# A change to a kernel

A Trainium2 kernel in raw Bass. Each change is traced through the code before it is run; then its result is given, and at the end why.

## The inputs

From the reference program:

~~~python
D_MODEL = 1024
BATCH = 1
SEQ = 256
DEPTH = 1
MIX_WIDTH = 512
N_BRANCH = 4
MLA_HEADS = 8
QK_NOPE = 64
QK_ROPE = 32
V_HEAD = 64
Q_LORA = 384
KV_LORA = 256
ROPE_THETA = 10000.0
Q_BLOCK = 128
POOL_WINDOWS = (2, 4, 8, 16)
POOL_GROUP = MIX_WIDTH // 4
SSD_HEADS = 8
SSD_HEADDIM = 64
SSD_GROUPS = 2
SSD_STATE = 64
SSD_CHUNK = 128
CONV_WIDTH = 4
SSD_XBC = SSD_HEADS * SSD_HEADDIM + 2 * SSD_GROUPS * SSD_STATE
LRU_BLOCKS = 8
LRU_BLOCK = MIX_WIDTH // LRU_BLOCKS
LRU_C = 8.0
D_FF = 4 * D_MODEL
PLE_DIM = 256
EPS = 1e-6
SPLIT_SIZES = (Q_LORA, KV_LORA, QK_ROPE,
               MIX_WIDTH,
               MIX_WIDTH, SSD_XBC, SSD_HEADS,
               MIX_WIDTH, MIX_WIDTH,
               N_BRANCH * D_MODEL)
IN_COLS = sum(SPLIT_SIZES)
DEPTH_2 = 2
HEAD_DIM = 64
N_HEADS = D_MODEL // HEAD_DIM
ATTN_WIDTH = N_HEADS * HEAD_DIM
ATTN_SCALE = HEAD_DIM ** -0.5
N_MIXERS = 4
ROW_CHUNK = 128
REL_BUCKETS = 32
REL_MAX_DIST = 2048
SB_CLIP = 60.0
NSA_KV_HEADS = 4
def setup_inputs(seed=0):
    out = dict(first_inputs(seed))
    for name, value in second_inputs(seed + 1).items():
        if name != "x":
            out[name + "_2"] = value
    return out
def setup_inputs(seed=0):
    import zlib
    import numpy as np
    out = dict(_drawn_inputs(seed))
    spreads = {}
    factors = {'q_norm': 8.0,
     'kv_norm': 2.879,
     'lru_b_a': 60.42,
     'lru_b_i': 30.833,
     'g_ple': 4.548,
     'rel_table_2': 6.982,
     'ln2_g_2': 8.77,
     'ln2_b_2': 11.67,
     'ssd_conv_b': 4.332}
    for name, (base, spread) in spreads.items():
        noise = np.random.default_rng([zlib.crc32(name.encode()), seed]).standard_normal(out[name].shape)
        drawn = base * np.exp(spread * noise) if base else spread * noise
        out[name] = jnp.asarray(drawn.astype(out[name].dtype))
    for name, factor in factors.items():
        out[name] = (out[name] * factor).astype(out[name].dtype)
    return out
~~~

## The kernel

This version passes the check below. Parts that the changes do not touch are left out, as marked.

~~~python
from contextlib import ExitStack
import numpy as np
import concourse.bass as bass
from concourse import mybir
F32 = mybir.dt.float32
BF16 = mybir.dt.bfloat16
F16 = mybir.dt.float16
I32 = mybir.dt.int32
ALU = mybir.AluOpType
ACT = mybir.ActivationFunctionType
AX = mybir.AxisListType
P = 128
S = 256
T = S // P
D = 1024
KD = D // P
# ... lines 17 to 27 left out
NE = 16
# ... lines 29 to 36 left out
W_POW, A_POW = 2.0 ** 8, 2.0 ** 3
SUM_POW = W_POW * A_POW
# ... lines 39 to 43 left out
FF0, DIL0, DOUT0, MOE0, SBI0, SBO0, MOE1 = 24, 43, 61, 63, 87, 93, 95
# ... lines 45 to 58 stand in the diff
    return sum(by_slots(i) for i in range(j))
# ... lines 60 to 85 left out
PARAM_ROWS = (("g_mix", 8), ("q_norm", 3), ("kv_norm", 2), ("pool_scale", 4), ("ssd_conv_w", 24),
# ... lines 87 to 96 left out
def constants():
# ... lines 98 to 101 left out
    tri = (i[:, None] <= i[None, :]).astype(f)
    ones = np.ones((P, P), f)
# ... lines 104 to 117 left out
    logf = (np.log(np.maximum(n, 1).astype(f) / f(16)) / f(np.log(2048 / 16))).astype(f)
    large = np.minimum(16 + (logf * f(16)).astype(np.int32), 31)
    bucket = np.where(n < 16, n, large)
    onehot = (np.arange(32)[:, None] == bucket[None, :]).astype(f)
    d = 128 + i[:, None] - np.arange(S)[None, :]
# ... lines 123 to 130 stand in the diff
    ctx = ExitStack()
    with ctx:
        sems = {}
        def sig(name):
            if name not in sems:
                sems[name] = ctx.enter_context(nc.semaphore(name))
            return sems[name]
        def sb(name, shape, dt=F32):
            return ctx.enter_context(nc.sbuf_tensor(name, shape, dt))
        w_ring = sb("w_ring", [P, RING, HALF])
        w_hi = sb("w_hi", [P, HIS, HALF // 2])
        x_tok = sb("x_tok", [P, T, D])
        x_norm = sb("x_norm", [P, T, D])
# ... lines 144 to 150 stand in the diff
        lru_w = sb("lru_w", [P, 2, KM, P])
        pool_w = sb("pool_w", [P, KM, P])
        ARENA = 24640
        arena = sb("arena", [P, ARENA])
        ps = ctx.enter_context(nc.psum_tensor("ps", [P, 8, 512], F32))
        ident, count = mats[:, 0, :], mats[:, 1, :]
        tri3 = mats[:, 2:5, :].rearrange("p a b -> p (a b)")
# ... lines 158 to 164 stand in the diff
            assert at[0] <= ARENA, at[0]
            return arena[:, at[0] - n:at[0]]
        gates = take(T * 4 * D).rearrange("p (t n) -> p t n", t=T)
# ... lines 168 to 185 left out
        half = lambda v: v.bitcast(F16)
# ... lines 187 to 221 left out
        mx = stats[:, 60:62]
# ... lines 223 to 229 stand in the diff
        mx8 = sb("mx8", [P, 8])
        ms_part = sb("ms_part", [P, 2, T])
        pos_f = sb("pos_f", [P, T])
        zero16 = sb("zero16", [P, 512], BF16)
        den = sb("den", [P, 16])
# ... lines 235 to 289 left out
        hT_hi, hT_lo = (half(take(S * DE // P)).rearrange("p (b n) -> p b n", b=2) for _ in range(2))
        score = take(T * NE)
        r_v, r_rank, r_cmp, r_sel, r_gate = (take(T * NE) for _ in range(5))
        r_gs = take(8)
# ... lines 294 to 311 stand in the diff
        for e in "ADAADDAD" + "A" * 8:
            _n[e] += 1
            EVAC.append((sig("out_by_act" if e == "A" else "out_by_dve"), _n[e]))
# ... lines 315 to 327 left out
        def _(sp):
# ... lines 329 to 341 left out
            def latent(n):
                for h in (2 * n, 2 * n + 1):
                    k = slice(4 * (h % 2), 4 * (h % 2) + 4)
                    dst = place(h)
                    sp.dma_start(dst[:, :, 0:288], w_in[:, k, C_KV:C_KV + 288]).then_inc(sig(f"w_landed{h % RING}"), 16)
                    sp.dma_start(dst[:, :, 288:296], w_in[:, k, C_DT:C_DT + 8]).then_inc(sig(f"w_landed{h % RING}"), 16)
# ... lines 348 to 352 left out
            sp.dma_start(crow[:, :], a["c_rows"]).then_inc(sig("ld_rows"), 16)
            sp.dma_start(brow[:, :], bcast(a["p_brow"], 24 + NE)).then_inc(sig("ld_rows"), 16)
# ... lines 355 to 377 left out
            sp.dma_start(x_tok[:, :, :], a["x"].rearrange("o (t p) d -> (o p) t d", p=P)).then_inc(sig("ld_x"), 16)
# ... lines 379 to 415 left out
            def gb(m):
                layer, name = m // 2, ("ln1", "ln2")[m % 2]
                sp.wait_ge(sig("x_full"), m + 1)
                if m == 0:
                    sp.wait_ge(sig("dil_pv"), KD)
                sp.dma_start(ln_gb[:, 0, :], bcast(a[name + "_g_2"], D, layer * D)).then_inc(sig("ld_gb"), 16)
                sp.dma_start(ln_gb[:, 1, :], bcast(a[name + "_b_2"], D, layer * D)).then_inc(sig("ld_gb"), 16)
            def experts(layer, n0, gains=None):
# ... lines 424 to 432 stand in the diff
                        place_free(h)
                        dst = place(h).rearrange("p (o k) n -> p o k n", o=1)
                        for c, w in ((slice(0, DE), wg), (slice(DE, 2 * DE), wu)):
                            sp.dma_start(dst[:, :, :, c], w[:, expert(j, b), 4 * i:4 * i + 4, :])\
                                .then_inc(sig(f"w_landed{h % RING}"), 16)
                def down(j, b):
                    h = 2 * n0 + EXPERT_AT["down", j, b]
                    place_free(h)
# ... lines 441 to 456 stand in the diff
                    gate_up(j, 1)
                    down(j, 0)
                down(NE // 2 - 1, 1)
# ... lines 460 to 473 left out
            for i in range(2 * T):
                t, c = i // 2, slice(512 * (i % 2), 512 * (i % 2) + 512)
                sp.wait_ge(sig("out_ready"), i + 1)
                sp.dma_start(out[0, t * P:(t + 1) * P, c], x_tok[:, t, c]).then_inc(sig("stored"), 16)
            sp.wait_ge(sig("stored"), 16 * 2 * T)
        @block.gpsimd
        def _(pool):
# ... lines 481 to 521 left out
            for m in range(4):
                rsqrt_tiles(6 + m)
                if m < 3:
                    pool.wait_ge(sig("ld_gb"), 16 + 32 * (m + 1))
                    pool.wait_ge(sig(("moe_hT", "qkv_out", "moe_hT")[m]), (2, 22, NE + 2)[m])
# ... lines 527 to 531 left out
        def _(pe):
# ... lines 533 to 596 left out
            def gemm_T(n, bank, chunks, between=None):
                for b in range(2):
                    w_h, w_l = weights(2 * n + b)
                    for c in range(chunks):
                        o, cols = (c % 2) * S, slice(c * P, (c + 1) * P)
                        for k in range(4):
                            kk = 4 * b + k
                            for i, (v, u) in enumerate(((w_h, 0), (w_h, S), (w_l, 0))):
                                ins = pe.matmul(ps[:, bank + c // 2, o:o + S], v[:, k, cols], act16[:, kk, u:u + S],
                                                start=(kk + i + c % 2 == 0), stop=(kk == KD - 1 and i == 2),
                                                skip_group_check=True)
# ... lines 608 to 827 left out
            def split_T(n, aT, bank, ready, later=0):
                for b in range(2):
                    ready(b)
                    w_h, w_l = weights(2 * n + b, later)
                    for c in range(4):
                        for k in range(4):
                            kk = 4 * b + k
                            cols = slice(c * P, (c + 1) * P)
                            pe.matmul(ps[:, bank + c, :], w_h[:, k, cols], aT[:, kk, :], start=(kk == 0), stop=False,
                                      skip_group_check=True)
# ... lines 838 to 981 left out
            def dil_o_ready(t, b):
                pe.wait_ge(sig("dil_lo"), KD // 2 * (b + 1))
            gemm_tiles(DOUT0, (0, 2), dil_o_ready, mid={(1, 0, 1): lambda: turn_tile(5, 0)})
            def experts(layer, n0, turn):
# ... lines 986 to 995 left out
                def gate_up(j, b, t, made=False, part=(0, 1)):
                    for i in part:
                        h = 2 * n0 + EXPERT_AT["up", j, b, i]
                        w_h, w_l = operands(h) if made else weights(h)
                        for k in range(4):
                            ins = products(4 + 2 * b + t, aT_hi, aT_lo, 4 * i + k, slice(t * P, (t + 1) * P), w_h, w_l, k)
# ... lines 1002 to 1011 stand in the diff
                        ins.then_inc(sig("w_used"), 1)
                def turn_h(b, j):
                    pe.wait_ge(sig("moe_h"), NE * layer + 1 + b + j * 2)
# ... lines 1015 to 1019 left out
                def turn_few(b, j):
                    pe.wait_ge(sig("moe_h"), NE * layer + 1 + b + j * 2)
# ... lines 1022 to 1024 left out
                def spread_h(b, j):
                    pe.wait_ge(sig("moe_h"), NE * layer + 1 + b + j * 2)
                    for f in range(2):
                        ins = pe.matmul(ps[:, 4 + b, f * S:(f + 1) * S], h_tok[:, b, 0, f * P:(f + 1) * P],
                                        tok_of, start=True, stop=True)
                    ins.then_inc(sig("moe_hT_pe"), 1)
# ... lines 1031 to 1037 stand in the diff
                        for m, (u, v) in enumerate(((hT_hi, w_h), (hT_hi, w_l), (hT_lo, w_h))):
                            for h in range(2):
                                ins = pe.matmul(ps[:, 6 + h, :], u[:, b, c], v[:, f, h * 512:(h + 1) * 512],
                                                start=(b + f + m == 0), stop=(b == 1 and f == 1 and m == 2),
# ... lines 1042 to 1052 stand in the diff
                    pe.wait_ge(sig("moe_hT"), NE * layer + 1 + b + j * 2)
                    w_h, w_l = weights(2 * n0 + EXPERT_AT["down", j, b])
                    for t in tiles:
                        for f in range(2):
                            c = slice(f * S + t * P, f * S + (t + 1) * P)
                            for u, v in ((hT_hi, w_h), (hT_hi, w_l), (hT_lo, w_h)):
                                for h in range(2):
                                    ins = pe.matmul(ps[:, 2 * t + h, :], u[:, b, c], v[:, f, h * 512:(h + 1) * 512],
                                                    start=False, stop=(last and f == 1 and u is hT_lo),
                                                    skip_group_check=True)
                    if last and t == 0:
                        ins.then_inc(sig("first_tile"), 1)
# ... lines 1065 to 1099 stand in the diff
                        gate_up_few(j, 1)
                        if by_slots(j - 1):
# ... lines 1102 to 1121 stand in the diff
                        turn(1, j)
                        down(1, j, (0,))
                        down(0, j, (1,))
# ... lines 1125 to 1131 stand in the diff
                    put(0, j)
                    turn(1, j)
# ... lines 1134 to 1147 stand in the diff
                pe.wait_ge(sig("ld_router"), 16)
                router(0)
                pe.wait_ge(sig("xp_act"), 4 * turn + 4)
                pe.wait_ge(sig("xp_dve"), 4 * turn + 4)
# ... lines 1152 to 1160 stand in the diff
                    pair(j)
# ... lines 1162 to 1174 left out
            def sb_r(m):
# ... lines 1176 to 1178 left out
                for j in range(2):
                    pe.matmul(ps[:, 4 + j, 0:384], low, sb_l[m][:, j, :], start=True, stop=False,
                              skip_group_check=True)
                    ins = pe.matmul(ps[:, 4 + j, P:S], ones, sb_l[m][:, j, S:384], start=False, stop=True,
                                    skip_group_check=True)
# ... lines 1184 to 1200 left out
            def sb_o_ready(t, b):
                pe.wait_ge(sig("sb_lo"), KD // 2 * (b + 1))
            gemm_tiles(SBO0, (0, 2), sb_o_ready, mid={(1, 0, 1): lambda: turn_tile(7, 0)})
            experts(1, MOE1, 7)
        def turned_tile(eng, copy, i, t, half, done, norm):
            eng.wait_ge(sig("xp_pe"), KD * i + 4 * t + 2 * half + 2)
# ... lines 1207 to 1213 left out
        def _(act):
            def copy(dst, src, scale=1.0, bias=None):
                if bias is not None:
                    return act.activation(dst, src, ACT.Identity, scale=scale, bias=bias)
                return act.activation(dst, src, ACT.Copy, scale=scale)
            def hi(h, used=0, turns=0):
# ... lines 1220 to 1223 left out
                copy(hi16(h)[:, 0:kn * c], w_ring[:, h % RING, 0:kn * c], W_POW).then_inc(sig("w_hi"), 1)
# ... lines 1225 to 1236 left out
            def tile_high(i, t, gains):
                for b in range(2):
                    src = ps[:, TURN_BANKS[i][t] + b, :].rearrange("p (k s) -> p k s", k=4)
                    dst = act16[:, 4 * b:4 * b + 4, t * P:(t + 1) * P]
                    act.wait_ge(sig("xp_pe"), KD * i + 4 * t + 2 * b + 2)
# ... lines 1242 to 1422 left out
            def ple_gate(dst, src):
                act.activation(dst, src, ACT.Sigmoid, scale=1.0 / SUM_POW).then_inc(sig("ple_gate"), 1)
# ... lines 1425 to 1456 left out
            def dil_back(m, i):
# ... lines 1458 to 1460 left out
                copy(e, ps[:, 5 + i % 2, 0:384]).then_inc(sig("dil_eT_act"), 1)
            def dil_spread(m):
# ... lines 1463 to 1465 left out
                copy(dil_o, ps[:, 7, S:2 * S]).then_inc(sig("dil_rc"), 1)
            def dil_high(m):
                act.wait_ge(sig("dil_o"), m + 1)
                copy(act16[:, m, 0:S], dil_o, A_POW).then_inc(sig("dil_hi"), 1)
# ... lines 1470 to 1475 left out
            def experts(layer, n0, turn):
# ... lines 1477 to 1479 left out
                def next_split(h, j):
                    if j < NE // 2 - 1:
                        split(h, j)
                    elif layer == 0 and h < 8:
                        hi(2 * SBI0 + h - 6)
                def tile_rounded(t):
# ... lines 1486 to 1488 left out
                    copy(aT_hi[:, :, t * P:(t + 1) * P], rowsT[:, :, t * P:(t + 1) * P], A_POW).then_inc(sig("aT_hi"), 1)
# ... lines 1490 to 1496 left out
                act.activation(score, ps[:, 5, 0:T * NE], ACT.Exp, scale=-1.0).then_inc(sig("router_exp"), 1)
# ... lines 1498 to 1505 left out
                def h_high(b, j):
                    act.wait_ge(sig("moe_hT_pe"), NE * layer + 1 + b + j * 2)
                    n, bank = S if by_slots(j) else 2 * S, 4 + (b if few(j) else 2 * b)
                    copy(hT_hi[:, b, 0:n], ps[:, bank, 0:n]).then_inc(sig("moe_hT_hi"), 1)
                def y_high(j):
# ... lines 1511 to 1550 stand in the diff
            experts(0, MOE0, 5)
            for t in range(T):
                turned_tile(act, copy, 6, t, 0, "xp_act", 1)
                act.wait_ge(sig("xp_dve"), 4 * 6 + 2 * t + 2)
                act.drain()
                copy(sbq16[:, :, t * P:(t + 1) * P], actT[:, :, t * P:(t + 1) * P], A_POW).then_inc(sig("aT_hi"), 1)
# ... lines 1557 to 1564 left out
            def sb_high(m):
                act.wait_ge(sig("sb_pv"), m + 1)
                copy(act16[:, m, 0:S], ps[:, 6 + m % 2, 0:S], A_POW).then_inc(sig("sb_hi"), 1)
# ... lines 1568 to 1585 left out
        def _(dve):
# ... lines 1587 to 1610 left out
            def tile_low(i, t, gains):
                for b in range(2):
                    src = ps[:, TURN_BANKS[i][t] + b, :].rearrange("p (k s) -> p k s", k=4)
                    rows = act16[:, 4 * b:4 * b + 4, :]
# ... lines 1615 to 2166 left out
            def rank_of_four(v, rank, tmp, init):
                dve.tensor_copy(rank, init)
                dve.drain()
                for s in (1, 2, 3):
                    c = tmp[:, :, 0:4 - s]
                    dve.tensor_tensor(c, v[:, :, 0:4 - s], v[:, :, s:4], ALU.is_ge)
                    dve.drain()
                    dve.tensor_tensor(rank[:, :, s:4], rank[:, :, s:4], c, ALU.add)
                    dve.drain()
                    dve.tensor_tensor(rank[:, :, 0:4 - s], rank[:, :, 0:4 - s], c, ALU.subtract)
                    dve.drain()
            def experts(layer, n0, turn):
# ... lines 2179 to 2181 left out
                def tile_rest(t):
                    c = slice(t * P, (t + 1) * P)
                    dve.wait_ge(sig("aT_hi"), 4 * layer + t + 1)
                    dve.scalar_tensor_tensor(out=aT_lo[:, :, c], in0=rowsT[:, :, c], scalar=A_POW, in1=aT_hi[:, :, c],
                                             op0=ALU.mult, op1=ALU.subtract).then_inc(sig("aT_lo"), 1)
# ... lines 2187 to 2210 left out
                g4 = lambda v: v.rearrange("p (g e) -> p g e", e=4)
# ... lines 2212 to 2219 left out
                rank_of_four(g4(r_v), g4(r_rank), g4(r_cmp), rank0)
                dve.tensor_scalar(r_sel, r_rank, 2.0, None, ALU.is_lt)
                dve.drain()
                dve.tensor_tensor(r_cmp, r_sel, r_v, ALU.mult)
                dve.drain()
# ... lines 2225 to 2231 stand in the diff
                dve.tensor_tensor(r_sel, r_sel, score, ALU.mult)
                dve.drain()
                dve.tensor_reduce(r_den[:, 0:T], tg(r_sel), AX.X, ALU.add)
# ... lines 2235 to 2241 left out
                def next_split(h, j):
                    if j < NE // 2 - 1:
# ... lines 2244 to 2301 stand in the diff
                def h_low(b, j):
                    dve.wait_ge(sig("moe_hT_hi"), NE * layer + 1 + b + j * 2)
                    n, bank = S if by_slots(j) else 2 * S, 4 + (b if few(j) else 2 * b)
# ... lines 2305 to 2329 stand in the diff
                    if j == 0:
                        route()
# ... lines 2332 to 2346 stand in the diff
                if 6 * j + r < 3 * NE:
# ... lines 2348 to 2388 left out
            def sb_rest(m):
                dve.wait_ge(sig("sb_r"), m + 1)
                dve.tensor_tensor(sb_z[m], sb_z[m], ps[:, 4:6, 0:384], ALU.subtract).then_inc(sig("sb_d"), 1)
            def sb_low(m):
                dve.wait_ge(sig("sb_hi"), m + 1)
                dve.scalar_tensor_tensor(out=act16[:, m, S:2 * S], in0=ps[:, 6 + m % 2, 0:S], scalar=A_POW,
                                         in1=act16[:, m, 0:S], op0=ALU.mult, op1=ALU.subtract).then_inc(sig("sb_lo"), 1)
# ... lines 2396 to 2413 left out
def kernel(**inputs):
# ... lines 2415 to 2419 left out
    rows = [np.asarray(inputs[n]).reshape(-1, P) for n, _ in PARAM_ROWS]
# ... lines 2421 to 2433 left out
~~~

## The check

Each version is built for the chip and then run in the instruction-level simulator with its race detector on. The run must end, and the outputs must be finite and agree with the reference within bounds. A version can fail by a data race, a semaphore race, a deadlock, NaN or inf, wrong values, a read of memory that it has not written, or a refusal by the build. The simulator fills memory that was never written with NaN and refuses most reads of bytes that still belong to an earlier tile. The race detector takes semaphore waits and drains, with what follows from them, as order. Queue order serves between TensorE's matmuls and transposes, except in the row-tile case below; on another engine it does not order a compute instruction's write after an earlier compute instruction's read, whatever the distance. It also counts as data races, when nothing orders them, two engines on one PSUM bank and 32-partition quadrant, reads included; two matmuls from different row tiles of one tiling mode into one bank and quadrant; and two Pool instructions in which different Q7 cores both read or both write the same 16 partitions, the cores being counted from each operand's start partition. A wait on an engine's compute instruction covers its earlier compute instructions. Most reads of SBUF or PSUM bytes last written under another tensor's name are refused, padding included.

## Change 1, to the kernel above

~~~diff
--- before.py
+++ after.py
@@ -45,14 +45,19 @@
 SLOTS = MOE1 + 24
 def in_experts(n):
     return MOE0 <= n < SBI0 or MOE1 <= n < SLOTS
-GROUP_RANK = (0, 0, 2, 1, 2, 1, 3, 3)
-GROUP_PAIR = (0, 1, 0, 0, 1, 1, 0, 1)
-FIRST_FEW = 2
-ROUTE_PE = {"counts": 1, "tokens": 2, "rows": 3, "gates": 7}
-ROUTE_ACT = {"tokens": 1, "rows": 2}
-ROUTE_DVE = {"groups": 1, "slots": 2, "rows": 3}
+PAIR_GROUP = "0TXYAYZZ"
+PAIR_HALF = (0, 1, 1, 0, 0, 1, 0, 1)
+SLOT_GROUPS = "XYZ"
+GROUP_NAMES = "TAXYZ"
+GROUP_TABLE = ((0, 4, 8, 12), (4, 4, 8, 12), (4, 0, 0, 0), (8, 8, 4, 4), (12, 12, 12, 8))
+GATHERS = 1
+GATHER_BANKS = (5, 4, 7, 6, 7, 6)
+ROUTE_PE = {"counts": 1, "tokens": 2, "rows": (3, 4, 5, 7, 8, 9), "gates": 6}
+ROUTE_DVE = {"best": 1, "groups": 2, "slots": 3, "tokens": 4, "rows": 5}
 def few(j):
-    return GROUP_RANK[j] >= 2
+    return PAIR_GROUP[j] in SLOT_GROUPS
+def block_of(j):
+    return SLOT_GROUPS.index(PAIR_GROUP[j])
 def by_slots(j):
     return few(j) and j < 7
 def slot_pairs(j):
@@ -123,8 +128,14 @@
     rel = np.stack([(d >= 0) & (d <= 128), (d >= 0) & (d % 4 == 0), (d >= 0) & (d % 16 == 0)], 1)
     relmask = np.where(rel, f(0), f(NEG)).astype(f)
     inv = (f(1) / (f(10000.0) ** (np.arange(0, ROPE, 2).astype(f) / f(ROPE)))).astype(f)
-    rank0 = np.tile(np.array([3, 2, 1, 0], f), 8)
-    rows = np.concatenate([inv, rank0]).reshape(1, 48).repeat(P, 0).astype(f)
+    rank0 = np.array([3, 2, 1, 0], f)
+    table = [np.array(r) for r in GROUP_TABLE]
+    others = [["T" if g == t else SLOT_GROUPS[g - (g > t)] for g in range(4)] for t in range(4)]
+    table += [np.array([-4096 if others[t][g] == "T" else P * SLOT_GROUPS.index(others[t][g]) - 1 for t in range(4)])
+              for g in range(4)]
+    table += [np.array([float(g == max(t, 1)) for t in range(4)]) for g in range(4)]
+    rows = np.concatenate([inv, rank0] + table).reshape(1, 72).repeat(P, 0)
+    rows = np.concatenate([rows] + [i[:, None] + P * c for c in range(3)], axis=1).astype(f)
     return {"c_mats": mats, "c_band": band.astype(f), "c_onehot": onehot,
             "c_relmask": relmask.reshape(P, 3 * S), "c_rows": rows}
 def build(nc, a, out):
@@ -144,7 +155,7 @@
         actT = sb("actT", [P, KD, S])
         ln_gb = sb("ln_gb", [P, 2, D])
         mats = sb("mats", [P, 10, P])
-        crow = sb("crow", [P, 48])
+        crow = sb("crow", [P, 75])
         brow = sb("brow", [P, 24 + NE])
         pcol = sb("pcol", [P, NCOL])
         stats = sb("stats", [P, 64])
@@ -158,7 +169,8 @@
         tri, ones = mats[:, 2, :], mats[:, 3, :]
         sb_top = mats[:, 5:8, :].rearrange("p a b -> p (a b)").unsqueeze(1).broadcast_to([P, 2, 384])
         low, cmask = mats[:, 8, :], mats[:, 9, :]
-        inv_freq, rank0 = crow[:, 0:16], crow[:, 16:48].rearrange("p (g e) -> p g e", e=4)
+        inv_freq, rank0 = crow[:, 0:16], crow[:, 16:20].unsqueeze(1).broadcast_to([P, 8, 4])
+        group_table, slot_at = crow[:, 20:72].rearrange("p (r g) -> p r g", g=4), crow[:, 72:75]
         at = [0]
         def take(n):
             at[0] += n
@@ -223,7 +235,7 @@
         p_tok = u_om[:, 0:T * DE].rearrange("p (t n) -> p t n", t=T)
         pT = hilo(u_om[:, T * DE:2 * T * DE])
         pos_i = sb("pos_i", [P, T], I32)
-        group_at = sb("group_at", [P, 3], I32)
+        group_at = sb("group_at", [P, 5], I32)
         router_w = sb("router_w", [P, KD, NE])
         bn_part = sb("bn_part", [P, T, 2, 6])
         bn_mv = sb("bn_mv", [P, T, 2])
@@ -294,18 +306,19 @@
         r_gr = take(8)
         r_best = take(8)
         r_den = take(4)
-        r_n, r_rk, r_off, r_mask = (take(4) for _ in range(4))
-        r_eq, r_base = take(12), take(3)
+        r_cnt, r_n, r_top, r_prod, r_tab = take(12), take(4), take(4), take(52), take(13)
+        r_max = take(1)
         r_pos = take(T * 4)
         r_slot = take(T)
-        r_gate1, r_own, r_few = (take(T * 4) for _ in range(3))
-        slot_of = take(T * S).rearrange("p (t s) -> p t s", t=T)
+        r_gate_t, r_gate_a, r_own = (take(T * 4) for _ in range(3))
+        r_few = take(3 * 4)
+        slot_of = take(T * 3 * P).rearrange("p (t s) -> p t s", t=T)
         tok_of = take(S)
-        tok16 = half(take(S)).rearrange("p (c s) -> p c s", c=2)
+        tok16 = half(take(3 * S // 2)).rearrange("p (c s) -> p c s", c=3)
         y_hi, y_lo = (half(take(D // 2)) for _ in range(2))
-        u_xg = take(KD * S)
-        xg_hi, xg_lo = (half(u).rearrange("p (k s) -> p k s", k=KD) for u in (u_xg[:, 0:KD * S // 2], u_xg[:, KD * S // 2:]))
-        rowsT = u_xg.rearrange("p (k s) -> p k s", k=KD)
+        u_xg = take(KD * 3 * P)
+        xg_hi, xg_lo = (half(u).rearrange("p (k s) -> p k s", k=KD) for u in (u_xg[:, 0:KD * 3 * P // 2], u_xg[:, KD * 3 * P // 2:]))
+        rowsT = u_xg[:, 0:KD * S].rearrange("p (k s) -> p k s", k=KD)
         rel_dram = nc.dram_tensor("rel_rows_dram", [H2, 384], F32, kind="Internal").ap()
         block = ctx.enter_context(nc.Block())
         EVAC, _n = [], {"A": 0, "D": 0}
@@ -424,9 +437,12 @@
                 wg = a["exp_w_gate_2"][layer].rearrange("e (k p) n -> p e k n", p=P)
                 wu = a["exp_w_up_2"][layer].rearrange("e (k p) n -> p e k n", p=P)
                 wd = a["exp_w_down_2"][layer].rearrange("e (k p) n -> p e k n", p=P)
-                group = [0]
+                group = {"0": 0}
+                def group_load(name):
+                    c, values = GROUP_NAMES.index(name), GROUP_TABLE[GROUP_NAMES.index(name)]
+                    group[name] = sp.value_load(group_at[0:1, c:c + 1], min_val=min(values), max_val=max(values))
                 def expert(j, b):
-                    return bass.ds(group[GROUP_RANK[j]] + (2 * GROUP_PAIR[j] + b), 1)
+                    return bass.ds(group[PAIR_GROUP[j]] + (2 * PAIR_HALF[j] + b), 1)
                 def gate_up(j, b):
                     for i in range(2):
                         h = 2 * n0 + EXPERT_AT["up", j, b, i]
@@ -441,16 +457,18 @@
                     sp.dma_start(place(h).rearrange("p (o k) n -> p o k n", o=1), wd[:, expert(j, b), :, :])\
                         .then_inc(sig(f"w_landed{h % RING}"), 16)
                 for j in range(NE // 2):
-                    if GROUP_RANK[j] and len(group) == 1:
-                        sp.wait_ge(sig("route_dve"), 6 * layer + ROUTE_DVE["groups"])
-                        for r in range(3):
-                            group.append(sp.value_load(group_at[0:1, r:r + 1], min_val=4, max_val=12))
+                    if j == 2:
+                        for name in "XYAZ":
+                            group_load(name)
                     if few(j):
                         gate_up(j, 0)
                         down(j - 1, 1)
                     else:
                         if j:
                             down(j - 1, 1)
+                        if j == 1:
+                            sp.wait_ge(sig("route_dve"), 10 * layer + ROUTE_DVE["groups"])
+                            group_load("T")
                         gate_up(j, 0)
                     if j == 0 and gains is not None:
                         gb(gains)
@@ -1002,10 +1020,10 @@
                         if t == T - 1:
                             ins.then_inc(sig("w_used"), 1)
                 def gate_up_few(j, b):
-                    c = GROUP_RANK[j] - 2
+                    c = block_of(j)
                     for i in range(2):
-                        if j == FIRST_FEW and b == 0:
-                            pe.wait_ge(sig("route_dve"), 6 * layer + ROUTE_DVE["rows"] + 2 * i + 1)
+                        if b == 0:
+                            pe.wait_ge(sig("route_dve"), 10 * layer + ROUTE_DVE["rows"] + 2 * c + i)
                         w_h, w_l = weights(2 * n0 + EXPERT_AT["up", j, b, i])
                         for k in range(4):
                             ins = products(4 + b, xg_hi, xg_lo, 4 * i + k, slice(c * P, (c + 1) * P), w_h, w_l, k)
@@ -1031,7 +1049,9 @@
                 def down_few(b, j):
                     pe.wait_ge(sig("moe_hT"), NE * layer + 1 + b + j * 2)
                     if b == 0 and slot_pairs(j):
-                        pe.wait_ge(sig("moe_y_lo"), 3 * layer + slot_pairs(j))
+                        pe.wait_ge(sig("moe_y_lo"), 4 * layer + slot_pairs(j))
+                    elif b == 0:
+                        pe.wait_ge(sig("route_dve"), 10 * layer + ROUTE_DVE["rows"] + 5)
                     w_h, w_l = weights(2 * n0 + EXPERT_AT["down", j, b])
                     for f in range(2):
                         c = slice(f * P, (f + 1) * P)
@@ -1042,11 +1062,11 @@
                                                 skip_group_check=True)
                     ins.then_inc(sig("w_used"), 1)
                 def to_tokens(j):
-                    pe.wait_ge(sig("moe_y_lo"), 3 * layer + slot_pairs(j) + 1)
+                    pe.wait_ge(sig("moe_y_lo"), 4 * layer + slot_pairs(j) + 1)
                     for t in range(T):
                         for y in (y_hi, y_lo):
                             for h in range(2):
-                                pe.matmul(ps[:, 2 * t + h, :], tok16[:, GROUP_RANK[j] - 2, t * P:(t + 1) * P],
+                                pe.matmul(ps[:, 2 * t + h, :], tok16[:, block_of(j), t * P:(t + 1) * P],
                                           y[:, h * 512:(h + 1) * 512], start=False, stop=False, skip_group_check=True)
                 def down(b, j, tiles=(0, 1)):
                     last = b == 1 and j == NE // 2 - 1
@@ -1065,35 +1085,39 @@
                     if t == T - 1:
                         ins.then_inc(sig("w_used"), 1)
                 def counts():
+                    pe.wait_ge(sig("route_dve"), 10 * layer + ROUTE_DVE["best"])
                     g = [r_best[:, 4 * t:4 * t + 4] for t in range(T)]
-                    pe.matmul(ps[:, 5, 0:4], tri, g[0], start=True, stop=True)
-                    pe.matmul(ps[:, 5, 4:8], ones, g[0], start=True, stop=False)
-                    pe.matmul(ps[:, 5, 4:8], tri, g[1], start=False, stop=True)
-                    pe.matmul(ps[:, 5, 8:12], ones, g[0], start=True, stop=False)
-                    pe.matmul(ps[:, 5, 8:12], ones, g[1], start=False, stop=True).then_inc(sig("route_pe"), 1)
-                def turn_slots():
-                    pe.wait_ge(sig("route_dve"), 6 * layer + ROUTE_DVE["slots"])
-                    for c in range(2):
-                        for t in range(T):
-                            ins = pe.transpose(ps[:, 5, c * S + t * P:c * S + (t + 1) * P],
-                                               slot_of[:, t, c * P:(c + 1) * P], ident)
+                    pe.matmul(ps[:, 3, 0:4], tri, g[0], start=True, stop=True)
+                    pe.matmul(ps[:, 3, 4:8], ones, g[0], start=True, stop=False)
+                    pe.matmul(ps[:, 3, 4:8], tri, g[1], start=False, stop=True)
+                    pe.matmul(ps[:, 3, 8:12], ones, g[0], start=True, stop=False)
+                    pe.matmul(ps[:, 3, 8:12], ones, g[1], start=False, stop=True).then_inc(sig("route_pe"), 1)
+                def empty(b):
+                    pe.matmul(ps[:, b, :], zero16[:, 0:P], zero16[:, :], start=True, stop=False, skip_group_check=True)
+                def slot_rows():
+                    pe.wait_ge(sig("route_dve"), 10 * layer + ROUTE_DVE["slots"])
+                    for t in range(T):
+                        ins = pe.matmul(ps[:, 5, t * P:(t + 1) * P], r_slot[:, t:t + 1].broadcast_to([P, P]), ident,
+                                        start=True, stop=True)
                     ins.then_inc(sig("route_pe"), 1)
                 def gather(q):
-                    for i in range(2):
-                        k = 2 * q + i
+                    c = slice(q // 2 * P, (q // 2 + 1) * P)
+                    for i in range(4):
+                        k = 4 * (q % 2) + i
                         for t in range(T):
-                            ins = pe.matmul(ps[:, (5, 4, 7, 6)[q], i * S:(i + 1) * S], x_tok[:, t, k * P:(k + 1) * P],
-                                            slot_of[:, t, :], start=(t == 0), stop=(t == T - 1))
+                            ins = pe.matmul(ps[:, GATHER_BANKS[q], i * P:(i + 1) * P], x_tok[:, t, k * P:(k + 1) * P],
+                                            slot_of[:, t, c], start=(t == 0), stop=(t == T - 1))
                     ins.then_inc(sig("route_pe"), 1)
                 def gather_gates():
-                    pe.wait_ge(sig("route_dve"), 6 * layer + ROUTE_DVE["rows"])
-                    for c in range(2):
+                    for c in range(3):
                         for t in range(T):
                             ins = pe.matmul(ps[:, 5, 4 * c:4 * c + 4], slot_of[:, t, c * P:(c + 1) * P],
                                             r_own[:, 4 * t:4 * t + 4], start=(t == 0), stop=(t == T - 1))
                     ins.then_inc(sig("route_pe"), 1)
+                def gathered(q):
+                    pe.wait_ge(sig("route_dve"), 10 * layer + ROUTE_DVE["rows"] + q)
                 def pair(j):
-                    gathers = j == FIRST_FEW - 1
+                    gathers = j == GATHERS
                     turn = turn_few if by_slots(j) else spread_h if few(j) else turn_h
                     if few(j):
                         turn(0, j)
@@ -1102,20 +1126,20 @@
                             to_tokens(j - 1)
                     elif j == 0:
                         gate_up(j, 0, 1, True)
+                        counts()
                         gate_up(j, 1, 1, True, (0,))
                         turn(0, j)
-                        counts()
                         gate_up(j, 1, 1, True, (1,))
+                        pe.wait_ge(sig("route_dve"), 10 * layer + ROUTE_DVE["groups"])
+                        empty(3)
                     else:
-                        if j == 1:
-                            pe.wait_ge(sig("route_dve"), 6 * layer + ROUTE_DVE["slots"])
                         gate_up(j, 0, 1, True)
                         if by_slots(j - 1):
                             to_tokens(j - 1)
                         gate_up(j, 1, 0)
                         turn(0, j)
                         if gathers:
-                            turn_slots()
+                            slot_rows()
                         gate_up(j, 1, 1, True)
                     if j == NE // 2 - 1:
                         down(0, j, (0,))
@@ -1125,7 +1149,7 @@
                         down(1, j, (1,))
                         return
                     if gathers:
-                        pe.wait_ge(sig("route_act"), 5 * layer + ROUTE_ACT["tokens"])
+                        pe.wait_ge(sig("route_dve"), 10 * layer + ROUTE_DVE["tokens"])
                         pe.wait_ge(sig("x_full"), 2 * layer + 2)
                         gather(0)
                     put = down_few if by_slots(j) else down
@@ -1134,14 +1158,21 @@
                     if gathers:
                         gather(1)
                         gather(2)
+                        gathered(0)
+                        gather_gates()
                         pe.wait_ge(sig("moe_hT"), NE * layer + 2 + j * 2)
                         gather(3)
-                        gather_gates()
                     if few(j + 1):
                         gate_up_few(j + 1, 0)
                     else:
                         gate_up(j + 1, 0, 0)
+                    if gathers:
+                        gathered(2)
+                        gather(4)
                     put(1, j)
+                    if gathers:
+                        gathered(3)
+                        gather(5)
                 pe.wait_ge(sig("aT_lo"), 4 * layer + 1)
                 gate_up(0, 0, 0)
                 turn_tile(turn, 1)
@@ -1152,9 +1183,8 @@
                 gate_up(0, 1, 0, False, (0,))
                 router(1).then_inc(sig("logits"), 1)
                 gate_up(0, 1, 0, False, (1,))
-                for b in range(4):
-                    pe.matmul(ps[:, b, :], zero16[:, 0:P], zero16[:, :], start=True, stop=False,
-                              skip_group_check=True)
+                for b in range(3):
+                    empty(b)
                 pe.wait_ge(sig("router_exp"), layer + 1)
                 pe.wait_ge(sig("aT_lo"), 4 * layer + 2)
                 for j in range(NE // 2):
@@ -1511,40 +1541,46 @@
                     act.wait_ge(sig("w_used"), 2 * n0 + EXPERT_AT["down", j, 1] + 1)
                     copy(y_hi, ps[:, 6:8, :].rearrange("p b n -> p (b n)"), A_POW / SUM_POW).then_inc(sig("moe_y_hi"), 1)
                 def gathered(q):
-                    act.wait_ge(sig("route_pe"), 7 * layer + ROUTE_PE["rows"] + q)
-                    copy(xg_hi[:, 2 * q:2 * q + 2, :], ps[:, (5, 4, 7, 6)[q], :].rearrange("p (k s) -> p k s", k=2), A_POW)\
+                    act.wait_ge(sig("route_pe"), 9 * layer + ROUTE_PE["rows"][q])
+                    k, c = slice(4 * (q % 2), 4 * (q % 2) + 4), slice(q // 2 * P, (q // 2 + 1) * P)
+                    copy(xg_hi[:, k, c], ps[:, GATHER_BANKS[q], :].rearrange("p (k s) -> p k s", k=4), A_POW)\
                         .then_inc(sig("route_act"), 1)
                 def pair(j):
-                    gathers = j == FIRST_FEW - 1
+                    gathers = j == GATHERS
                     if j and by_slots(j - 1) and not few(j):
                         y_high(j - 1)
                     silu(0, j)
+                    if j == GATHERS + 1:
+                        gathered(5)
                     if j and by_slots(j - 1) and few(j):
                         y_high(j - 1)
                     split(4, j)
                     split(5, j)
                     h_high(0, j)
-                    if gathers:
-                        act.wait_ge(sig("route_pe"), 7 * layer + ROUTE_PE["tokens"])
-                        copy(tok16, ps[:, 5, :].rearrange("p (c s) -> p c s", c=2), SUM_POW / A_POW)
-                        copy(tok_of, ps[:, 5, S:2 * S]).then_inc(sig("route_act"), 1)
-                    next_split(6, j)
-                    if gathers or few(j):
+                    if j:
+                        next_split(6, j)
+                    if j == 0 or gathers or few(j):
                         silu(1, j)
                         if gathers:
                             gathered(0)
-                        next_split(7, j)
+                        if j:
+                            next_split(7, j)
                     else:
                         next_split(7, j)
                         silu(1, j)
                     if few(j):
                         next_split(8, j)
                     h_high(1, j)
+                    if j == 0:
+                        next_split(6, j)
+                        next_split(7, j)
                     if gathers:
                         for q in range(1, 4):
                             gathered(q)
                     if not few(j):
                         next_split(8, j)
+                    if gathers:
+                        gathered(4)
                     next_split(9, j)
                 for j in range(NE // 2):
                     pair(j)
@@ -2225,7 +2261,7 @@
                 dve.tensor_reduce(r_gs, g4(r_cmp), AX.X, ALU.add)
                 dve.drain()
                 rank_of_four(g4(r_gs), g4(r_gr), g4(r_best), rank0[:, 0:T, :])
-                dve.tensor_scalar(r_best, r_gr, 1.0, None, ALU.is_lt)
+                dve.tensor_scalar(r_best, r_gr, 1.0, None, ALU.is_lt).then_inc(sig("route_dve"), 1)
                 dve.drain()
                 dve.tensor_tensor(g4(r_sel), g4(r_sel), r_best.unsqueeze(2).broadcast_to([P, 8, 4]), ALU.mult)
                 dve.drain()
@@ -2244,58 +2280,67 @@
                         split(n0, h, j)
                     elif layer == 0 and h < 8:
                         lo(2 * SBI0 + h - 6)
+                def top_group():
+                    dve.wait_ge(sig("route_pe"), 9 * layer + ROUTE_PE["counts"])
+                    dve.tensor_copy(r_cnt, ps[:, 3, 0:12])
+                    dve.drain()
+                    dve.scalar_tensor_tensor(out=r_n, in0=rank0[:, 0, :], scalar=0.125, in1=r_cnt[:, 8:12],
+                                             op0=ALU.mult, op1=ALU.add)
+                    dve.drain()
+                    dve.tensor_reduce(r_max, g4(r_n), AX.X, ALU.max)
+                    dve.drain()
+                    dve.tensor_tensor(r_top, r_n, r_max.broadcast_to([P, 4]), ALU.is_ge)
+                    dve.drain()
+                    dve.tensor_tensor(g4(r_prod), group_table, r_top.unsqueeze(1).broadcast_to([P, 13, 4]), ALU.mult)
+                    dve.drain()
+                    dve.tensor_reduce(r_tab, g4(r_prod), AX.X, ALU.add)
+                    dve.drain()
+                    dve.tensor_copy(group_at[:, :], r_tab[:, 0:5]).then_inc(sig("route_dve"), 1)
                 def route():
-                    dve.wait_ge(sig("route_pe"), 7 * layer + ROUTE_PE["counts"])
-                    dve.tensor_copy(r_n, ps[:, 5, 8:12])
-                    dve.drain()
-                    dve.tensor_scalar(r_n[:, 0:1], r_n[:, 0:1], 2.0 * S, None, ALU.add)
-                    dve.drain()
-                    rank_of_four(g4(r_n), g4(r_rk), g4(r_cmp[:, 0:4]), rank0[:, 0:1, :])
-                    for r in range(3):
-                        dve.scalar_tensor_tensor(out=r_eq[:, 4 * r:4 * r + 4], in0=r_rk, scalar=r + 1.0, in1=rank0[:, 0, :],
-                                                 op0=ALU.is_equal, op1=ALU.mult)
-                    dve.tensor_scalar(r_mask, r_rk, 2.0, -8.0 * S, ALU.is_lt, ALU.mult)
-                    dve.tensor_scalar(r_off, r_rk, 1.0 * P, -2.0 * P - 1.0, ALU.mult, ALU.add)
-                    dve.drain()
-                    dve.tensor_reduce(r_base, g4(r_eq), AX.X, ALU.add)
-                    dve.tensor_tensor(r_off, r_off, r_mask, ALU.add)
-                    dve.drain()
-                    dve.tensor_scalar(group_at[:, :], r_base, -4.0, 12.0, ALU.mult, ALU.add).then_inc(sig("route_dve"), 1)
-                    dve.tensor_tensor(g4(r_pos), g4(ps[:, 5, 0:8]), r_off.unsqueeze(1).broadcast_to([P, T, 4]), ALU.add)
-                    dve.tensor_scalar(r_mask, r_rk, 1.0, None, ALU.is_equal)
+                    dve.tensor_tensor(g4(r_pos), g4(r_cnt[:, 0:8]), r_tab[:, 5:9].unsqueeze(1).broadcast_to([P, T, 4]), ALU.add)
                     dve.drain()
                     dve.tensor_tensor(r_pos, r_pos, r_best, ALU.mult)
-                    for t in range(T):
-                        e = slice(t * NE, (t + 1) * NE)
-                        dve.tensor_tensor(g4(r_cmp[:, e]), g4(r_gate[:, e]), r_mask.unsqueeze(2).broadcast_to([P, 4, 4]), ALU.mult)
+                    for v, mask in ((r_cmp, r_top), (r_rank, r_tab[:, 9:13])):
+                        for t in range(T):
+                            e = slice(t * NE, (t + 1) * NE)
+                            dve.tensor_tensor(g4(v[:, e]), g4(r_gate[:, e]), mask.unsqueeze(2).broadcast_to([P, 4, 4]), ALU.mult)
                     dve.drain()
                     dve.tensor_reduce(r_slot, g4(r_pos), AX.X, ALU.add)
-                    for t in range(T):
-                        for dst, v in ((r_gate1, r_cmp), (r_own, r_gate)):
+                    for dst, v in ((r_gate_t, r_cmp), (r_gate_a, r_rank), (r_own, r_gate)):
+                        for t in range(T):
                             dve.tensor_reduce(dst[:, 4 * t:4 * t + 4],
                                               v[:, t * NE:(t + 1) * NE].rearrange("p (g e) -> p e g", e=4), AX.X, ALU.add)
                     dve.drain()
                     for t in range(T):
-                        for c in range(2):
+                        for c in range(3):
                             ins = dve.tensor_scalar(slot_of[:, t, c * P:(c + 1) * P], count, 1.0 * P * c,
                                                     r_slot[:, t:t + 1], ALU.add, ALU.is_equal)
                     ins.then_inc(sig("route_dve"), 1)
+                def slot_tokens():
+                    dve.wait_ge(sig("route_pe"), 9 * layer + ROUTE_PE["tokens"])
+                    for c in range(3):
+                        dve.tensor_scalar(tok16[:, c, :], ps[:, 5, 0:S], slot_at[:, c:c + 1], SUM_POW / A_POW,
+                                          ALU.is_equal, ALU.mult)
+                    dve.tensor_scalar(tok_of, ps[:, 5, 0:S], slot_at[:, 2:3], None, ALU.is_equal)\
+                        .then_inc(sig("route_dve"), 1)
                 def gathered(q):
-                    dve.wait_ge(sig("route_act"), 5 * layer + ROUTE_ACT["rows"] + q)
-                    dve.scalar_tensor_tensor(out=xg_lo[:, 2 * q:2 * q + 2, :],
-                                             in0=ps[:, (5, 4, 7, 6)[q], :].rearrange("p (k s) -> p k s", k=2), scalar=A_POW,
-                                             in1=xg_hi[:, 2 * q:2 * q + 2, :], op0=ALU.mult, op1=ALU.subtract)\
+                    dve.wait_ge(sig("route_act"), 6 * layer + q + 1)
+                    k, c = slice(4 * (q % 2), 4 * (q % 2) + 4), slice(q // 2 * P, (q // 2 + 1) * P)
+                    dve.scalar_tensor_tensor(out=xg_lo[:, k, c], in0=ps[:, GATHER_BANKS[q], :].rearrange("p (k s) -> p k s", k=4),
+                                             scalar=A_POW, in1=xg_hi[:, k, c], op0=ALU.mult, op1=ALU.subtract)\
                         .then_inc(sig("route_dve"), 1)
                 def weigh(b, j):
                     dve.wait_ge(sig("moe_silu"), NE * layer + b + 1 + j * 2)
-                    e, c = 2 * GROUP_PAIR[j] + b, GROUP_RANK[j] - 2
+                    e = 2 * PAIR_HALF[j] + b
                     if few(j):
+                        c = block_of(j)
                         ins = dve.scalar_tensor_tensor(out=h_tok[:, b, 0, :], in0=ps[:, 4 + b, DE:2 * DE],
                                                        scalar=r_few[:, 4 * c + e:4 * c + e + 1],
                                                        in1=e_silu[:, b, 0, :], op0=ALU.mult, op1=ALU.mult)
                     else:
                         for t in range(T):
-                            g = r_gate1[:, 4 * t + e:4 * t + e + 1] if GROUP_RANK[j] else r_gate[:, t * NE + e:t * NE + e + 1]
+                            v, n = {"0": (r_gate, NE), "T": (r_gate_t, 4), "A": (r_gate_a, 4)}[PAIR_GROUP[j]]
+                            g = v[:, t * n + e:t * n + e + 1]
                             ins = dve.scalar_tensor_tensor(out=h_tok[:, b, t, :], in0=ps[:, 4 + 2 * b + t, DE:2 * DE],
                                                            scalar=g, in1=e_silu[:, b, t, :], op0=ALU.mult, op1=ALU.mult)
                     ins.then_inc(sig("moe_h"), 1)
@@ -2305,25 +2350,31 @@
                     dve.tensor_tensor(hT_lo[:, b, 0:n], ps[:, bank, 0:n], hT_hi[:, b, 0:n], ALU.subtract)\
                         .then_inc(sig("moe_hT"), 1)
                 def y_low(j):
-                    dve.wait_ge(sig("moe_y_hi"), 3 * layer + slot_pairs(j) + 1)
+                    dve.wait_ge(sig("moe_y_hi"), 4 * layer + slot_pairs(j) + 1)
                     dve.scalar_tensor_tensor(out=y_lo, in0=ps[:, 6:8, :].rearrange("p b n -> p (b n)"), scalar=A_POW / SUM_POW,
                                              in1=y_hi, op0=ALU.mult, op1=ALU.subtract).then_inc(sig("moe_y_lo"), 1)
                 def pair(j):
-                    gathers = j == FIRST_FEW - 1
+                    gathers = j == GATHERS
                     if j and by_slots(j - 1) and not few(j):
                         y_low(j - 1)
                     weigh(0, j)
+                    if j == GATHERS + 1:
+                        gathered(5)
                     if j and by_slots(j - 1) and few(j):
                         y_low(j - 1)
                     split(n0, 4, j)
                     split(n0, 5, j)
                     h_low(0, j)
-                    next_split(6, j)
-                    if gathers or few(j):
+                    if gathers:
+                        slot_tokens()
+                    if j:
+                        next_split(6, j)
+                    if j == 0 or gathers or few(j):
                         weigh(1, j)
                         if gathers:
                             gathered(0)
-                        next_split(7, j)
+                        if j:
+                            next_split(7, j)
                     else:
                         next_split(7, j)
                         weigh(1, j)
@@ -2332,15 +2383,22 @@
                     if few(j):
                         next_split(8, j)
                     h_low(1, j)
+                    if j == 0:
+                        next_split(6, j)
+                        next_split(7, j)
                     if gathers:
-                        for q in range(1, 4):
+                        for q in range(1, 3):
                             gathered(q)
-                        dve.wait_ge(sig("route_pe"), 7 * layer + ROUTE_PE["gates"])
-                        dve.tensor_copy(r_few, ps[:, 5, 0:8])
+                        dve.wait_ge(sig("route_pe"), 9 * layer + ROUTE_PE["gates"])
+                        dve.tensor_copy(r_few, ps[:, 5, 0:12])
                         dve.drain()
+                        gathered(3)
                     if not few(j):
                         next_split(8, j)
+                    if gathers:
+                        gathered(4)
                     next_split(9, j)
+                top_group()
                 for j in range(NE // 2):
                     pair(j)
             def split(n0, r, j=0):
~~~

### Trace

Step 1. Hunks in order.
- Pair tables: `GROUP_RANK` gives way to `PAIR_GROUP`, `PAIR_HALF`, `GROUP_TABLE`, `GATHER_BANKS`; `few` is now j = 2, 3, 5, 6, 7.
- Constants: `crow` goes from 48 to 75 columns and `rank0` becomes a broadcast; `group_table` and `slot_at` are new.
- `group_at` has 5 columns. The arena gains routing scratch, wider `slot_of`, `tok16` and `u_xg`.
- SP: five `value_load`s, T at j = 1 and the rest at j = 2.
- PE: `counts` moves to bank 3; `empty(3)`, `slot_rows` in bank 5, six gathers, new waits in `gate_up_few` and `down_few`.
- ACT: six `gathered`, no token copy, splits 6 and 7 later in pair 0.
- DVE: `top_group`, `route`, `slot_tokens`, six `gathered`, `y_low` stride 4.

Step 2. Do the constants have the right width? `inv` 16 + `rank0` 4 + 13 table rows of 4 = 72, then three columns make 75. `crow[:, 20:72]` is 13 × 4 and `slot_at` is 72:75. `r_tab` 0:5 are T, A, X, Y, Z, 5:9 the offsets, 9:13 the mask `g == max(t, 1)`. The widths agree.

Step 3. Is every expert run once? With top group 0, the loads give T=0, A=4, X=4, Y=8, Z=12: group 0 by "0" half 0 and T half 1, group 4 by A half 0 and X half 1, then Y and Z with both halves. With top group 2: T=8, A=8, X=0, Y=4, Z=12: group 0 by "0" and X half 1, group 8 by A half 0 and T half 1. The largest index is 12 + 3 = 15. A group that is not top holds at most 128 of 256 tokens, and the 0.125 multiples make the top unique, so 128 slots suffice.

Step 4. Slot arithmetic: the first token of X has count 1 and offset -1, slot 0; Y starts at 127 + 1 = 128. T tokens get at most 256 - 4096, which matches no slot. `slot_rows` forms `r_slot.T` times `ident` over a stationary operand with step 0, so each row holds the slot of token n. `slot_tokens` compares it with p + 128c and scales by 256, legal in fp16. `tok_of` uses block 2, which is Z, and `spread_h` serves only j = 7, group Z. Correct.

Step 5. Semaphores per layer. `route_pe`: counts 1, tokens 2, gather(0..2) 3, 4, 5, gates 6, gather(3..5) 7, 8, 9. This matches `ROUTE_PE` and stride 9. `route_dve`: best 1, groups 2, slots 3, tokens 4, gathered(q) 5+q, ending at 10. `route_act` has 6. `by_slots` pairs 2, 3, 5, 6 give stride 4.

Step 6. Can pair 0 hang? DVE signals best, PE runs `counts` after `gate_up(0,0,1)`, DVE then runs `top_group` before `weigh(0,0)`. SP has issued `down(0,1)` before it waits for groups, so splits 4 and 5 can run. Splits 6 and 7 follow `h_high(1,0)`, whose `turn(1,0)` comes before `gate_up(1,0,0)` on PE. No cycle shows.

Step 7. Bank 3: PE writes the counts, DVE copies columns 0:12 to `r_cnt`, PE waits for groups before `empty(3)`, and `down(0,0)` follows. Ordered by `pe.wait_ge(sig("route_dve"), 10 * layer + ROUTE_DVE["groups"])`.

Step 8. Pair 1, each bank in PE order, layer 0.
- `slot_rows` writes bank 5. `turn(0,1)` waited on `moe_h`, so silu and weigh are done with it.
- `gather(0)` writes bank 5 after the tokens wait, which covers the reads of `slot_tokens`.
- `gather(1)` writes bank 4. `down(0,1)` waited on `moe_hT`, so `h_low(0,1)` has read it.
- `gather(2)` writes bank 7 after `turn(1,1)` waited for `weigh(1,1)`.
- `gathered(0)` waits `route_dve` 5, then the gates go to bank 5.
- `moe_hT` 4, then `gather(3)` writes bank 6.

Step 9. Next comes `gate_up_few(2, 0)`, with c = 0. Who still reads bank 4? At i = 0 its wait is `ROUTE_DVE["rows"] + 2 * c + i` = 5, already passed. It then writes through `products(4 + b, ...)`, bank 4. That bank holds the result of `gather(1)`, since `GATHER_BANKS[1]` is 4. Its readers are ACT `gathered(1)`, `copy(xg_hi[:, k, c], ps[:, GATHER_BANKS[q], :]...)`, and DVE `gathered(1)`, which raises `route_dve` to 6. Value 6 is awaited only at i = 1, after four k of products have been written. The removed form waited `rows + 2 * i + 1`, which covered q = 1 at i = 0.

Step 10. Does another wait close it? The `moe_hT` 4 wait rests on `h_low(1,1)`. DVE issues that before `for q in range(1, 3): gathered(q)`, and ACT issues `h_high(1,1)` before its own `gathered(1)`. Neither covers the reads of bank 4. `weights` for up(2,0,0): in SP issue order, pair 0 takes halves 0 to 5, up(1,0) 6 and 7, up(1,1) 8 and 9, down(1,0) 10, up(2,0) 11 and 12. Half 11 is `split(5, 1)` and half 12 is `next_split(6, 1)`, both ahead of `silu(1,1)` and `weigh(1,1)`. The bodies of `weights` and `products` and the table `EXPERT_AT` are left out, but a wait on those halves gives nothing later. So PE writes and ACT or DVE reads bank 4 in all four quadrants with no order between them. This is the collision that the Trainium skill's PSUM page describes, and the new products would also overwrite gathered rows not yet read.

Step 11. Remaining places. `gather(4)` into bank 7 waits for gathered(2), `gather(5)` into bank 6 for gathered(3). `down_few(0,2)` into 6 and 7 waits for gathered(5). `gate_up_few(2,1)` into bank 5 follows `turn(0,2)`, whose `weigh(0,2)` comes after the copy of `r_few`. For j = 3 the bank 4 reuse follows earlier turns. These are closed.

Step 12. Arena growth: scratch 86 - 31 = 55, gates 36 - 24 = 12, `slot_of` 256, `tok16` 128, `u_xg` 1024, in all 1475 words. The total depends on left-out lines, so the assert cannot be checked; a refusal is possible but nothing printed shows it.

Step 13. Weighing: the group algebra and the counts hold. The unordered reuse of bank 4 at `gate_up_few(2, 0)`, i = 0, exists on every schedule and is met in layer 0. The forecast is a data race on PSUM bank 4 between PE and the `gathered(1)` readers; wrong values would be its consequence without the detector.

Verdict before the run: it fails with a data race (chance of passing: 7 in 100).

### Result

The version failed with a data race.

~~~text
PsumBankConflict: PSUM bank conflict (core 0): PE WRITE(ps) and the earlier Activation READ(ps) both use PSUM bank 4, partitions 0-31, and nothing orders them: the earlier instruction is Activation instruction #408 and engine PE is only synchronized with Activation instructions through #407.
Prior Instruction I-9231 : ACT Activation wait:S[route_pe]>=4 out=[dt.float16@arena_set+17344:[[49280, 128], [384, 4], [1, 128]]] in=[dt.float32@ps_set+2048:[[4096, 128], [1, 512]], 0, 8, 0] func=ActivationFunctionType.Copy  update:S[route_act]++1
Current Instruction I-5840 :  PE Matmult wait:S[w_lo]>=138 out=[dt.float32@ps_set+2048:[[4096, 128], [1, 512]]] in=[dt.float16@w_hi_set+2048:[[8192, 128], [1, 512]], dt.float16@arena_set+15808:[[49280, 128], [1, 128]]] start_tensor_calc=True stop_tensor_calc=False tile_size=(128, 128) tile_position=(0, 0) 
~~~

## Trying a fix

Steps 9 and 10 found this fault. I-5840 is the first `gate_up_few(2, 0)` product into bank 4; I-9231, waiting `route_pe` 4 for `gather(1)`, is Activation #408, `gathered(1)`. At i = 0, PE awaits only `route_dve` 5, reaching #407. It needs 6.

~~~diff
--- before.py
+++ after.py
@@ -1024,5 +1024,5 @@
                     for i in range(2):
                         if b == 0:
-                            pe.wait_ge(sig("route_dve"), 10 * layer + ROUTE_DVE["rows"] + 2 * c + i)
+                            pe.wait_ge(sig("route_dve"), 10 * layer + ROUTE_DVE["rows"] + 2 * c + 1)
                         w_h, w_l = weights(2 * n0 + EXPERT_AT["up", j, b, i])
                         for k in range(4):
~~~

Value 6 comes after the DVE read of bank 4, itself ordered after the ACT read through `route_act` 2, so both readers precede the first product. `gather(1)` and the `h_low(1, 1)` that DVE needs are already issued, so no cycle shows. Blocks 1 and 2 wait for 8 and 10, both raised without these products. The main remaining risk is a later fault in pairs 2 to 7 or in layer 1 that this stop hid. Chance of passing: 77 in 100.

The patched version passed the check.

The run confirms the repair in the simulator; the patched version was not run on a chip. It cures the fault. It gives up only the overlap of the i = 0 products of `gate_up_few(2, 0)` with the reads of bank 4, and the wait at i = 1 is now redundant. "At i = 0, PE awaits only `route_dve` 5, reaching #407" is false: 5 reaches `gathered(0)`; #407 is `h_high(1, 1)`, reached through the `moe_hT` wait.

## Why change 1 failed

The rule comes from the message and the Trainium skill's PSUM page: two engines on one bank and quadrant need an order, reads included. The removed wait at i = 0 asked for both readers of the bank as well as for its operands.

A chip would be exposed too: that page reports a collision error and wrong reads, and the start write could also replace gathered rows not yet read (not run).

The trace in hindsight. The forecast before the first run was right. Step 9 decided it, and steps 9 and 10 hold.

Step 10 worked with `weights`, `products` and `EXPERT_AT` left out. The message settles the doubt: PE is not synchronized with the Activation read, whatever the waits on the halves cover.

Step 12 left the arena total open. Its growth recounts to 1475 words, and the version was built, so the limit held.

The traced fault was the only one named, and the patched version, which changes nothing but that wait, passes.

To carry over. When waits are split finer so that consumers start earlier, check each wait both as "operand ready" and as "destination bank free". Here the first half needed only `gathered(0)` for its data, but `gathered(1)` for bank 4.
